# A change to a kernel

A Trainium2 kernel in raw Bass. Each change is traced through the code before it is run; then its result is given, and at the end why.

## The inputs

From the reference program:

~~~python
D_MODEL = 1024
BATCH = 1
SEQ = 256
DEPTH = 2
GDN_HEADS = 4
GDN_DK = 128
GDN_DV = 128
CONV_WIDTH = 4
GDN_CHUNK = 64
ATT_HEADS = 4
ATT_DH = 128
IDX_HEADS = 4
IDX_DH = 64
TOPK_MAX = 256
Q_BLOCK = 128
GLA_HEADS = 4
GLA_DK = D_MODEL // 2 // GLA_HEADS
GLA_DV = D_MODEL // GLA_HEADS
GLA_RANK = 16
GLA_TAU = 16.0
GLA_CHUNK = 64
N_GROUPS = 4
EXPERTS_PER_GROUP = 8
N_EXPERTS = N_GROUPS * EXPERTS_PER_GROUP
TOP_K_EXPERTS = 2
D_EXPERT = 512
MOE_BLOCK = 128
ROPE_THETA = 10000.0
EPS = 1e-6
GDN_QK = GDN_HEADS * GDN_DK
GDN_V = GDN_HEADS * GDN_DV
ATT_W = ATT_HEADS * ATT_DH
EVEN_SPLITS = [GDN_QK, GDN_QK, GDN_V, GDN_V, GDN_HEADS, GDN_HEADS,
               ATT_W, ATT_W, ATT_W, IDX_HEADS * IDX_DH, IDX_DH, IDX_HEADS]
EVEN_IN = int(sum(EVEN_SPLITS))
EVEN_MIX = GDN_V + ATT_W
ODD_SPLITS = [GLA_HEADS * GLA_DK, GLA_HEADS * GLA_DK, GLA_HEADS * GLA_DV,
              GLA_HEADS * GLA_DV, GLA_RANK]
ODD_IN = int(sum(ODD_SPLITS))
ODD_MIX = GLA_HEADS * GLA_DV
def setup_inputs(seed=0):
    out = dict(first_inputs(seed))
    for name, value in second_inputs(seed + 1).items():
        if name != "x":
            out[name + "_2"] = value
    return out
def setup_inputs(seed=0):
    import zlib
    import numpy as np
    out = dict(_drawn_inputs(seed))
    spreads = {}
    factors = {'norm_mix': 2.814,
     'gdn_dt_bias': 8.0,
     'gdn_out_norm': 6.363,
     'gla_b_gate2': 3.718,
     'gla_out_norm': 8.0,
     'router_group_b': 8.0,
     'router_exp_b': 5.638,
     'b_gate_2': 8.0,
     'b_forget_2': 64.0,
     'mla_q_norm_2': 8.0,
     'mla_kv_norm_2': 8.0,
     'conv_b_2': 5.904,
     'conv_ln_g_2': 7.117,
     'conv_ln_b_2': 8.0,
     'b_router_group_2': 8.0,
     'b_router_expert_2': 7.271}
    for name, (base, spread) in spreads.items():
        noise = np.random.default_rng([zlib.crc32(name.encode()), seed]).standard_normal(out[name].shape)
        drawn = base * np.exp(spread * noise) if base else spread * noise
        out[name] = jnp.asarray(drawn.astype(out[name].dtype))
    for name, factor in factors.items():
        out[name] = (out[name] * factor).astype(out[name].dtype)
    return out
~~~

## The kernel

This version passes the check below. Parts that the changes do not touch are left out, as marked.

~~~python
from contextlib import ExitStack
import concourse.bass as bass
import concourse.mybir as mybir
import numpy as np
ALU = mybir.AluOpType
ACT = mybir.ActivationFunctionType
F32 = mybir.dt.float32
I32 = mybir.dt.int32
U32 = mybir.dt.uint32
AX = mybir.AxisListType
P = 128
D = 1024
KD = D // P
S = 256
NT = S // P
H = 4
CH = 64
NCH = S // CH
E = 32
NG, EG = 4, 8
CAP = 64
# ... lines 22 to 25 left out
NR = 6
SLOT = 4096
NP, PART = 8, 3072
# ... lines 29 to 45 left out
    def rotation(half, heads, width, first=0):
# ... lines 47 to 59 left out
    half = np.zeros((P, 2, CH))
# ... lines 61 to 124 left out
class Engine:
# ... lines 126 to 131 left out
    def skip(self, name, n=1):
        base, k = self.seen.setdefault(name, (0, 0))
        self.seen[name] = (base, k + n)
    def due(self, name, n=1):
        if self.loops:
            assert name in self.loops[-1][0] or n == 0, f"{name} in a loop"
        self.skip(name, n)
        return self.value(name)
# ... lines 140 to 171 left out
def build(nc, a, vec_at, vec_w, dense_at, out):
    ctx = ExitStack()
    with ctx:
        slab_words = NR * SLOT + vec_w + 2 * KD * S + 2 * S + 18517
        slab = ctx.enter_context(nc.sbuf_tensor("slab", [P, slab_words], F32))
        psum = ctx.enter_context(nc.psum_tensor("psum", [P, 8, 512], F32))
        sems = {n: ctx.enter_context(nc.semaphore(n)) for n in SIGNALS}
# ... lines 179 to 181 left out
        for s in range(NR):
            sems[f"slot{s}"] = ctx.enter_context(nc.semaphore(f"slot{s}"))
# ... lines 184 to 194 left out
        ring = view(0, NR, SLOT)
        parts = view(0, NP, PART)
# ... lines 197 to 225 left out
        mm = nc.tensor.matmul
        V, A = nc.vector, nc.scalar
        block = ctx.enter_context(nc.Block())
        def sl(s, k, at=0, n=None):
            w = SLOT // k
            return ring[:, s, :].rearrange("p (k n) -> p k n", k=k)[:, :, at:at + (n or w)]
# ... lines 232 to 244 left out
        def dense_fills(name, first=0, last=None):
            at, widths = dense_at[name]
            return [(wd[at + j], widths[j]) for j in range(first, len(widths) if last is None else last)]
# ... lines 248 to 251 left out
            return dense_fills(f"mix2_{l}")
        ADA_FREE = [j + 1 for j in range(ADA_FIRST)]
        EVEN_FREE = [3, 5, 7, 9, 11, 13, 15, 17] + [18 + j for j in range(2 * ADA - ADA_FIRST)] + [39, 41]
# ... lines 255 to 262 stand in the diff
        MIX2_UNITS = 52
        @block.sync
        def _(sp):
            early = max(sum(vec_at[n]) for n in EARLY)
# ... lines 267 to 269 left out
            free = [0] * (NR * SLOT // 1024)
            def wait_free(first, size, until):
                own = range(first // 1024, (first + size) // 1024)
                need = max(free[u] for u in own)
                if need > at[2]:
                    sp.wait_ge(sems["unit_done"], need)
# ... lines 276 to 279 left out
            def fill(f, until):
                first = after(at[0], SLOT)
                wait_free(first, SLOT, until)
                src, n = f
                sp.dma_start(ring[:, first // SLOT, 0:n], src[:, 0:n]).then_inc(sems[f"slot{first // SLOT}"], 16)
# ... lines 285 to 288 left out
            def experts(l, kind):
                pair, triples = a[f"pairs{kind}"][l], a[f"triples{kind}"][l]
                early, ring_fill = len(EARLY_AT), 0
                last = len(PAIR_FREE[kind]) - 1
                def early_fills():
# ... lines 294 to 296 left out
                    sp.dma_start(view(SPREAD[0], 2048), pair[last, :, 0:2048]).then_inc(sems["spread_in"], 16)
                    for j in (4, 5):
                        sp.dma_start(view(SPREAD[j], 512), pair[last, :, 512 * j:512 * j + 512]).then_inc(sems["spread_in"], 16)
                for j in range(last):
# ... lines 301 to 306 stand in the diff
                sp.dma_start(view(first, SLOT - HELD), pair[last, :, HELD:]).then_inc(sems["spread_in"], 16)
                ring_fill += 1
                at[1] += PAIR_UNITS[kind]
                n = TRI_UNITS[kind]
                for i in range(TRI):
                    for j in range(early if i == 0 else 0, n):
# ... lines 313 to 316 left out
                        sp.dma_start(parts[:, first // PART, :], triples[i, j]).then_inc(sems[PART_IN[first // PART]], 16)
# ... lines 318 to 347 left out
        def slot(q):
            first = after(q.at, SLOT)
            s = first // SLOT
            q.at = (first + SLOT) % (NR * SLOT)
            q.e.wait_ge(sems[f"slot{s}"], q.due(f"slot{s}", 16))
            return s
# ... lines 354 to 364 left out
        def accumulate(out_ap, pairs):
            for n, (lhs, rhs) in enumerate(pairs):
                ins = mm(out_ap, lhs, rhs, start=(n == 0), stop=(n == len(pairs) - 1), skip_group_check=True)
            return ins
# ... lines 369 to 382 left out
        def pe_features(u, s, src, c0, first=None, width=512):
# ... lines 384 to 391 left out
            ins.then_inc(sems["unit_done"], 1)
        def pe_tokens(u, s, src, c0, n, tile, k=KD):
            b = u.bank()
            accumulate(psum[:, b, 0:n], [(src[:, i, P * tile:P * tile + P], sl(s, k)[:, i, c0:c0 + n])
                                         for i in range(k)]).then_inc(sems["unit_done"], 1)
        def act_unit(q, b, dst, func=ACT.Copy, n=512, shape=None, **kw):
            q.e.wait_ge(sems["unit_done"], q.due("unit_done"))
            src = psum[:, b % 4, 0:n]
            if shape is not None:
                src = src.rearrange("p (a b) -> p a b", a=shape)
            return A.activation(dst, src, func, **kw).then_inc(sems["lin_read"], 1)
        NSQ = view(A0 + 3200, KD, S)
        def act_squares(q, dst, wait=True):
            for b in range(KD // 2):
# ... lines 406 to 408 left out
                A.activation(dst[:, c, :], xT[:, c, :], ACT.Square, scale=D ** -0.5).then_inc(sems["sq_ready"], 1)
# ... lines 410 to 420 left out
        def act_root(q, dst, src):
            q.e.wait_ge(sems["moment_ready"], q.due("moment_ready"))
            A.activation(dst, src, ACT.Sqrt, bias=EPS6).then_inc(sems["root_ready"], 1)
# ... lines 424 to 426 left out
            V.reciprocal(rstd[:, 0, :], rstd[:, 0, :]).then_inc(sems["dve_step"], 1)
            q.e.wait_ge(sems["dve_step"], q.due("dve_step"))
# ... lines 429 to 432 left out
        def act_shift(q, dst, shift):
            for k in range(KD):
                q.e.wait_ge(sems["scaled_ready"], q.due("scaled_ready"))
                A.activation(dst[:, k, :], dst[:, k, :], ACT.Identity, bias=shift[:, k:k + 1]).then_inc(sems["norm_ready"], 1)
# ... lines 437 to 443 left out
            ins.then_inc(sems["unit_done"], 1)
# ... lines 445 to 453 left out
            q.e.wait_ge(sems["unit_done"], q.due("unit_done"))
# ... lines 455 to 485 left out
        def dve_ada(q, l, steps, first, last):
            q.e.wait_ge(sems["ada_read"], q.due("ada_read", steps))
            j = ADA * l + first // 4
            V.tensor_reduce(mod_raw[:, first:last], ada_parts(j, j + steps), AX.X, ALU.add).then_inc(sems["dve_step"], 1)
            q.e.wait_ge(sems["dve_step"], q.due("dve_step"))
            V.tensor_tensor(modc[:, first:last], mod_raw[:, first:last], v(f"ada_b{l}")[:, first:last], ALU.add).then_inc(sems["dve_step"], 1)
            q.e.wait_ge(sems["dve_step"], q.due("dve_step"))
        def dve_coef(q, half, gain):
            V.scalar_tensor_tensor(out=coef, in0=modc[:, 24 * half + 8:24 * half + 16], scalar=1.0, in1=gain,
                                   op0=ALU.add, op1=ALU.mult).then_inc(sems["dve_step"], 1)
            q.e.wait_ge(sems["dve_step"], q.due("dve_step"))
# ... lines 497 to 504 left out
        def gains(m):
            if m < 2:
                return coef, modc[:, 24:32]
            return v(f"ln1_g_2{m - 2}"), v(f"ln1_b_2{m - 2}")
        def dve_router_weights(q, m, at):
            w, tmp, sums = v(ROUTER[m], KD, NG + E), view(at, KD, NG + E), view(at + 288, 2, NG + E)
            gain, shift = gains(m)
            V.tensor_tensor(tmp, w, along(shift, NG + E), ALU.mult)
            V.tensor_tensor(w, w, along(gain, NG + E), ALU.mult).then_inc(sems["dve_step"], 1)
            q.e.wait_ge(sems["dve_step"], q.due("dve_step"))
# ... lines 515 to 527 left out
        def pe_turn_tokens(q, m, b, turn_banks, rbank):
# ... lines 529 to 537 left out
            for k in (2 * b, 2 * b + 1):
                g = 64 * (k % 2)
                ins = mm(psum[g:g + NG + E, rbank, 0:S], w[:, k, :], xT[:, k, :], start=(b == 0), stop=(b == 3),
                         skip_group_check=True)
# ... lines 542 to 554 left out
            q.e.wait_ge(sems["dve_step"], q.due("dve_step"))
            for t in range(NT):
                ins = V.bn_aggr(spread[:, t, :], stats[:, t].rearrange("p a b -> p (a b)"))
            ins.then_inc(sems["dve_step"], 1)
            q.e.wait_ge(sems["dve_step"], q.due("dve_step"))
            mean, var = spread[:, :, 0], spread[:, :, 1]
            if m < 2:
                V.tensor_tensor(power, mean, mean, ALU.mult).then_inc(sems["dve_step"], 1)
                q.e.wait_ge(sems["dve_step"], q.due("dve_step"))
# ... lines 564 to 569 left out
                ins.then_inc(sems["dve_step"], 1)
                q.e.wait_ge(sems["dve_step"], q.due("dve_step"))
# ... lines 572 to 574 left out
        def act_token_scales(q, m, turn_banks, rbank):
# ... lines 576 to 584 left out
            for t in range(NT):
                for n in range(2):
                    ins = A.activation(xN[:, t, 512 * n:512 * n + 512].rearrange("p (a b) -> p a b", a=2),
                                       banks(turn_banks[2 * n], 2, 2, 512)[:, :, S * t:S * t + S], ACT.Identity,
                                       scale=invs[:, t:t + 1], bias=nmean[:, t:t + 1] if m >= 2 else ZERO)
            ins.then_inc(sems["tokens_ready"], 1)
        def pe_out(q, m, src, early, late, out_banks, turn_banks, weights_at, scales=None):
            w = [slot(q), slot(q)]
            for part in (early, late):
                if part is late:
                    q.e.wait_ge(sems["mix_ready"], q.due("mix_ready"))
                for n, b in enumerate(out_banks):
                    if part is early and n == 2 and m == 1:
                        q.e.wait_ge(sems["fill_read"], q.due("fill_read", 2))
                    for j in range(2):
                        c0 = P * (2 * (n % 2) + j)
# ... lines 601 to 610 left out
                        ins.then_inc(sems["unit_done"], 1)
# ... lines 612 to 619 left out
                q.e.wait_ge(sems["unit_done"], q.due("unit_done"))
# ... lines 621 to 634 left out
            dve_token_stats(q, 3, turn_banks).then_inc(sems["dve_step"], 1)
            dve_token_scales(q, m)
        class Attention:
# ... lines 638 to 652 left out
                                       op0=ALU.mult, op1=op).then_inc(sems["dve_step"], 1)
                q.e.wait_ge(sems["dve_step"], q.due("dve_step"))
                V.tensor_reduce(self.nmax[:, t, :], lg, AX.X, ALU.max, negate=True).then_inc(sems["max_ready"], 1)
            def act_exp(self, q, t):
                q.e.wait_ge(sems["max_ready"], q.due("max_ready"))
                for j in range(H):
                    ins = A.activation(self.lg[:, t, j, :], self.lg[:, t, j, :], ACT.Exp,
                                       bias=self.nmax[:, t, j:j + 1], accum_out=self.sums[:, t, j:j + 1])
# ... lines 661 to 663 left out
                V.reciprocal(self.sums[:, t, :], self.sums[:, t, :]).then_inc(sems["dve_step"], 1)
                q.e.wait_ge(sems["dve_step"], q.due("dve_step"))
# ... lines 666 to 712 left out
            V.tensor_copy(tab_f, tab_pos).then_inc(sems["dve_step"], 1)
            q.e.wait_ge(sems["dve_step"], q.due("dve_step"))
            for j, pos in ((0, 0), (1, 0), (2, 1)):
                V.tensor_scalar(tab_r, tab_f[:, pos, :], inv[:, j:j + 1], None, ALU.mult).then_inc(sems["dve_step"], 1)
                q.e.wait_ge(sems["dve_step"], q.due("dve_step"))
                V.tensor_scalar(tab_k, tab_r, 1.0 / TWO_PI, ROUND, ALU.mult, ALU.add).then_inc(sems["dve_step"], 1)
                q.e.wait_ge(sems["dve_step"], q.due("dve_step"))
                V.tensor_scalar(tab_k, tab_k, ROUND, None, ALU.subtract).then_inc(sems["dve_step"], 1)
                q.e.wait_ge(sems["dve_step"], q.due("dve_step"))
                V.scalar_tensor_tensor(out=tab_r, in0=tab_k, scalar=-C1, in1=tab_r, op0=ALU.mult, op1=ALU.add).then_inc(sems["dve_step"], 1)
                q.e.wait_ge(sems["dve_step"], q.due("dve_step"))
                V.scalar_tensor_tensor(out=tab_r, in0=tab_k, scalar=-C2, in1=tab_r, op0=ALU.mult, op1=ALU.add).then_inc(sems["dve_step"], 1)
                q.e.wait_ge(sems["dve_step"], q.due("dve_step"))
                V.tensor_scalar(tab_arg[:, j, 0, :], tab_r, PI, -PI, ALU.min, ALU.max)
                V.tensor_scalar(tab_r, tab_r, np.pi / 2, None, ALU.add).then_inc(sems["dve_step"], 1)
                q.e.wait_ge(sems["dve_step"], q.due("dve_step"))
                V.tensor_scalar(tab_k, tab_r, PI, -TWO_PI, ALU.is_gt, ALU.mult).then_inc(sems["dve_step"], 1)
                q.e.wait_ge(sems["dve_step"], q.due("dve_step"))
                V.tensor_tensor(tab_r, tab_r, tab_k, ALU.add).then_inc(sems["dve_step"], 1)
                q.e.wait_ge(sems["dve_step"], q.due("dve_step"))
                ins = V.tensor_scalar(tab_arg[:, j, 1, :], tab_r, PI, -PI, ALU.min, ALU.max)
                if j < 2:
                    ins.then_inc(sems["dve_step"], 1)
                    q.e.wait_ge(sems["dve_step"], q.due("dve_step"))
# ... lines 737 to 752 left out
            ins.then_inc(sems["unit_done"], 1)
# ... lines 754 to 757 left out
            ins.then_inc(sems["unit_done"], 1)
# ... lines 759 to 839 left out
                    ins.then_inc(sems["dve_step"], 1)
                    q.e.wait_ge(sems["dve_step"], q.due("dve_step"))
# ... lines 842 to 862 left out
                V.tensor_tensor(x, x, over(c, n), ALU.mult).then_inc(sems["dve_step"], 1)
                q.e.wait_ge(sems["dve_step"], q.due("dve_step"))
                ins = V.tensor_tensor(x, x, t1[:, 0:n, :], ALU.add)
                if i < len(parts) - 1:
                    ins.then_inc(sems["dve_step"], 1)
                    q.e.wait_ge(sems["dve_step"], q.due("dve_step"))
# ... lines 869 to 887 left out
                    V.tensor_scalar(score, relu[t][:, n, :], w, None, ALU.mult).then_inc(sems["dve_step"], 1)
                    q.e.wait_ge(sems["dve_step"], q.due("dve_step"))
                else:
                    V.scalar_tensor_tensor(out=score, in0=relu[t][:, n, :], scalar=w, in1=score,
                                           op0=ALU.mult, op1=ALU.add).then_inc(sems["dve_step"], 1)
                    q.e.wait_ge(sems["dve_step"], q.due("dve_step"))
# ... lines 894 to 896 left out
            ins.then_inc(sems["dve_step"], 1)
            q.e.wait_ge(sems["dve_step"], q.due("dve_step"))
            for n in range(TOPK // 8):
                V.max(best, work).then_inc(sems["dve_step"], 1)
                q.e.wait_ge(sems["dve_step"], q.due("dve_step"))
                V.match_replace(work, best, work, TAKEN).then_inc(sems["dve_step"], 1)
# ... lines 903 to 1306 left out
        def pe_gla_in(q):
            u = Units(q)
            s = slot(q)
            for k in range(KD):
                q.e.wait_ge(sems["norm_ready"], q.due("norm_ready"))
                g = k % 4
                ins = mm(psum[32 * g:32 * g + 32, 5, 0:S], sl(s, KD)[:, 0, 16 * k:16 * k + 32], hT[:, k, :], start=(k < 4), stop=(k >= 4),
                         skip_group_check=True)
# ... lines 1315 to 1354 left out
        def dve_gla_gates(q):
# ... lines 1356 to 1370 left out
            mid, last = c[:, :, CH // 2 - 1], c[:, :, CH - 1]
# ... lines 1372 to 1383 left out
        def act_gla_gates2(q):
# ... lines 1385 to 1388 left out
            A.activation(ebl, ebl, ACT.Exp, scale=1.0 / TAU).then_inc(sems["act_step"], 1)
            q.e.wait_ge(sems["act_step"], q.due("act_step"))
            A.activation(eq, eq, ACT.Exp, scale=1.0 / TAU).then_inc(sems["exp_done"], 1)
# ... lines 1392 to 1470 left out
        def act_gla_out(q):
            act_gla_fill(q, 0)
            q.e.wait_ge(sems["scan_out"], q.due("scan_out", NCH))
            A.activation(gsq, banks(4, 4, 2 * H, S), ACT.Square, scale=S ** -0.5).then_inc(sems["heads_squared"], 1)
# ... lines 1475 to 1531 left out
        xN = view(A0 + 6144, NT, D)
        xg = view(A0 + 8192, KD, P)
# ... lines 1534 to 1538 left out
        gated = view(A0 + 11776, NT, 2, CAP)
# ... lines 1540 to 1562 left out
        over_w13 = view(A0, 2, KD, P)
# ... lines 1564 to 1568 left out
        def pe_ranks(q, rbank):
            q.e.wait_ge(sems["route_done"], q.due("route_done"))
            mm(psum[:, rbank, 128:192], v("cum"), chosen.rearrange("p a b -> p (a b)"), start=True, stop=False,
               skip_group_check=True)
# ... lines 1573 to 1575 left out
        def dve_route(q, m, rbank):
# ... lines 1577 to 1620 left out
            V.tensor_tensor(gated, v("slots").unsqueeze(1).unsqueeze(1).broadcast_to([P, NT, 2, CAP]),
                            along(rank[:, :, 0:2], CAP), ALU.is_equal).then_inc(sems["place_ready"], 1)
# ... lines 1623 to 1648 left out
        def dve_window_gates(q):
            g4 = gate4.rearrange("p t (i g) -> p t i g", g=4)
            V.tensor_copy(g4[:, :, :, 1:], gates[:, :, 2:].rearrange("p t (i g) -> p t i g", g=3))
            V.tensor_tensor(spot[:, :, 2:], gates[:, :, 2:], over(sel[:, 2:], NT), ALU.mult).then_inc(sems["dve_step"], 1)
            q.e.wait_ge(sems["dve_step"], q.due("dve_step"))
# ... lines 1654 to 1662 stand in the diff
            V.tensor_reduce(den, gates, AX.X, ALU.add).then_inc(sems["dve_step"], 1)
            q.e.wait_ge(sems["dve_step"], q.due("dve_step"))
            V.tensor_tensor(den, den, gsum, ALU.mult).then_inc(sems["dve_step"], 1)
            q.e.wait_ge(sems["dve_step"], q.due("dve_step"))
            V.reciprocal(den, den).then_inc(sems["dve_step"], 1)
            q.e.wait_ge(sems["dve_step"], q.due("dve_step"))
# ... lines 1669 to 1674 stand in the diff
            return x[:, :, 4 * i:4 * i + 4] if isinstance(i, int) else x[:, :, bass.ds(4 * i, 4)]
        def dve_place(q, i):
            V.tensor_tensor(place.rearrange("p t (g n) -> p t g n", g=4), v("slots")[:, 0:WIN].unsqueeze(1).unsqueeze(1).broadcast_to([P, NT, 4, WIN]),
                            along(windows_of(rank4, i), WIN), ALU.is_equal).then_inc(sems["place_ready"], 1)
        def dve_gated(q, i):
            V.tensor_tensor(gated.rearrange("p t a b -> p t (a b)").rearrange("p t (g n) -> p t g n", g=4),
# ... lines 1681 to 1683 left out
        def act_route(q):
            q.e.wait_ge(sems["route_pre"], q.due("route_pre"))
            for t in range(NT):
                A.activation(gexp[:, t, :], lg[:, t, E:E + NG], ACT.Exp, bias=ntop[:, t, 0:1], accum_out=gsum[:, t:t + 1])
# ... lines 1688 to 1693 stand in the diff
                ins = accumulate(banks(2, 2, KD, P)[:, k, :], [(xN[:, t, P * k:P * k + P], spots[:, t, :]) for t in range(NT)])
                if k % 4 == 3:
                    ins.then_inc(sems["gathered"], 1)
        def pe_scatter(q, first, last, begin=False):
            for c in range(first, last):
# ... lines 1699 to 1728 stand in the diff
            q.e.wait_ge(sems["hidT_ready"], q.due("hidT_ready"))
            q.e.wait_ge(sems["xg_half"], q.due("xg_half"))
            w = slot(q) if kind == 1 else spread_slot(q)
            for half in range(2):
                if half == 1:
                    pe_turn_gates(q)
                    q.e.wait_ge(sems["xg_ready"], q.due("xg_ready"))
# ... lines 1736 to 1763 left out
        def pe_triple(q, kind, i, begin=False, last=False):
# ... lines 1765 to 1787 left out
            if not last:
                q.e.wait_ge(sems["xg_half"], q.due("xg_half"))
# ... lines 1790 to 1793 left out
            if not last:
                q.e.wait_ge(sems["xg_ready"], q.due("xg_ready"))
            pe_triple_down(q, fc, 1, extra)
        def pe_triple_down(q, fc, half, extra):
            for s in range(fc // 2):
                w = part(q)
                for j in range(2):
                    f = 2 * s + j
                    for g in (1, 2, 3, 0):
                        ins = mm(psum[WIN * g:WIN * g + WIN, 2 + half, :], hidT[:, f, WIN * g:WIN * g + WIN], weights_of(w, j, g, extra),
                                 start=(f == 0), stop=(f == fc - 1), skip_group_check=True)
                ins.then_inc(sems["unit_done"], 1)
        def act_gathered(q, m):
            gain, shift = gains(m)
            q.e.wait_ge(sems["gathered"], q.due("gathered"))
            q.skip("gathered")
# ... lines 1810 to 1815 stand in the diff
            for k in range(KD // 2, KD):
                ins = V.tensor_scalar(xg[:, k, :], banks(3, 1, 4, P)[:, k - 4, :], gain[:, k:k + 1], shift[:, k:k + 1], ALU.mult, ALU.add)
# ... lines 1818 to 1824 stand in the diff
            if not last:
                act_gathered(q, m)
            q.e.wait_ge(sems["hid_turned"], q.due("hid_turned"))
            A.activation(hidT[:, 0:f // P, :], banks(0, 1, f // P, P), ACT.Copy).then_inc(sems["hidT_ready"], 1)
            q.e.wait_ge(sems["unit_done"], q.due("unit_done", down))
            A.activation(ysl[:, 0:512], psum[:, 2, :], ACT.Copy).then_inc(sems["half_ready"], 1)
            q.skip("unit_done", 1 if pair or kind == 2 else 2)
        def dve_hidden(q, kind, units):
            f = 512 if kind == 1 else 256
            q.e.wait_ge(sems["unit_done"], q.due("unit_done", units))
            q.e.wait_ge(sems["silu_ready"], q.due("silu_ready"))
            up = psum[:, 1, :] if kind == 1 else psum[:, 0, f:2 * f]
            V.tensor_tensor(hid[:, 0:f], up, sil[:, 0:f], ALU.mult).then_inc(sems["hid_ready"], 1)
        def dve_gates_turned(q):
# ... lines 1839 to 1845 stand in the diff
        def dve_triple(q, m, kind, i, last=False):
            dve_gated(q, i)
            if not last:
                dve_place(q, i + 1)
            dve_hidden(q, kind, 8 if kind == 1 else 4)
            if not last:
                dve_gathered(q, m)
            dve_gates_turned(q)
            if not (last and kind == 1):
# ... lines 1855 to 1911 left out
        def act_finish(q, m):
# ... lines 1913 to 1918 left out
            A.activation(power, power, ACT.Sqrt, bias=EPS6 if m < 2 else EPS5).then_inc(sems["spread_root"], 1)
# ... lines 1920 to 1929 left out
        def dve_finish(q, m, kind):
# ... lines 1931 to 1950 left out
            scale, centre = psum[:, 4, 0:S], psum[:, 4, S:2 * S]
            if m < 2:
                gain, dst, done = (coef, hT, "scaled_ready") if m == 0 else (v("final"), xT, "norm_ready")
# ... lines 1954 to 1956 left out
            else:
                for b in range(4):
                    x = xT[:, 2 * b:2 * b + 2, :]
                    V.tensor_tensor(x, x, over(scale, 2), ALU.mult).then_inc(sems["dve_step"], 1)
# ... lines 1961 to 1983 left out
        def dve_experts(q, m, kind):
# ... lines 1985 to 1992 left out
            if m >= 2:
                gain = v(f"ln1_g_2{m - 2}")
# ... lines 1995 to 2007 left out
        def pe_over(pe, m, src, fc, gates_turned, first_read, results_read):
            ahead = 1 if m < 2 else 0
            landed = 160
            with pe.If(pe.value_load(flags[0:1, m:m + 1]) > WIN):
# ... lines 2012 to 2020 left out
                with pe.Fori(0, E) as e:
# ... lines 2022 to 2025 left out
                    for f in range(fc):
# ... lines 2027 to 2030 left out
                        ins.then_inc(over_sem(m, "up"), 1)
# ... lines 2032 to 2035 left out
        def act_over(act, m, fc):
            with act.If(act.value_load(flags[0:1, m:m + 1]) > WIN):
                with act.Fori(0, E * fc) as n:
                    act.wait_ge(over_sem(m, "up"), n + 1)
# ... lines 2040 to 2070 left out
        def pool_over(pool, m, fc):
            kind, l = (1, m) if fc == 4 else (2, m - 2)
            pair, triples = a[f"pairs{kind}"][l], a[f"triples{kind}"][l]
            def bring(dst, src):
                pool.dma_start(dst, src).then_inc(over_sem(m, "loaded"), 16)
            pool.wait_ge(sems["windows_ready"], m + 1)
            with pool.If(pool.value_load(flags[0:1, m:m + 1]) > WIN):
                for e in range(2):
                    for f in range(fc):
# ... lines 2080 to 2093 stand in the diff
                with pool.Fori(0, TRI) as i:
                    for g in range(3):
                        for f in range(fc):
                            pool.wait_ge(over_sem(m, "used"), i * (3 * fc) + ((2 + g) * fc + f + 1))
                            for j in range(2):
                                for s in range(4):
                                    c0 = P * f if kind == 1 else 256 * j + P * f
                                    bring(over_w13[:, j, 2 * s:2 * s + 2], blocks(triples[i, (4 * j if kind == 1 else 0) + s])[:, :, g, c0:c0 + P])
                            for half in range(2):
                                at = 8 + 2 * half + f // 2 if kind == 1 else 4 + half
                                bring(over_w2[:, 512 * half:512 * half + 512], blocks(triples[i, at])[:, f % 2, g, :])
        def pe_warm(bank, n):
            for _ in range(n):
                mm(psum[:, bank, :], ident, view(VEC + vec_at["cum64"][0], 512), start=True, stop=True, skip_group_check=True)
        def pe_moe(q, m, src, kind, rbank):
            if m < 2:
                q.skip("scale_ready")
# ... lines 2111 to 2114 left out
                        col = spread[:, t, 0:1] if n == 0 else invs[:, t:t + 1]
                        ins = mm(psum[:, 1, S * n + P * t:S * n + P * t + P], col.broadcast_to([P, P]), ident, start=True, stop=True)
                ins.then_inc(sems["rows_ready"], 1)
# ... lines 2118 to 2130 stand in the diff
            act_experts(q, m, kind)
            act_finish(q, m)
        def dve_moe(q, m, kind, rbank):
# ... lines 2134 to 2136 left out
            if m >= 2:
                q.skip("rows_ready")
# ... lines 2139 to 2170 left out
        def pe_mix2_in(q, l):
# ... lines 2172 to 2179 left out
            for k in range(KD):
                for rows_, c0, n in ((slice(CH, 96), 384, 32), (slice(0, H), 416, H)):
                    ins = mm(psum[rows_, b, S:2 * S], narrow(s, 420)[:, k, c0:c0 + n], xT[:, k, :], start=(k == 0), stop=(k == KD - 1),
                             skip_group_check=True)
# ... lines 2184 to 2223 left out
        def act_mix2_in(q):
# ... lines 2225 to 2240 left out
            A.activation(stat[:, 1, :], psum[:, 7, S:2 * S], ACT.Ln, bias=EPS5, scale=1.0 / 128).then_inc(sems["act_step"], 1)
            q.e.wait_ge(sems["act_step"], q.due("act_step"))
            A.activation(stat, stat, ACT.Exp, scale=-0.5, bias=ZERO).then_inc(sems["rstd_ready"], 1)
# ... lines 2244 to 2277 left out
        def act_fill(q, l, n, bank):
            q.e.wait_ge(sems["unit_done"], q.due("unit_done", n))
            b = w2("b_gate_2", l)
            for i in range(n):
                dc, j = q.filled // 4, q.filled % 4
                ins = A.activation(gts[:, dc, j, :], psum[:, bank, S * i:S * i + S], ACT.Identity,
                                   bias=b[:, j * KD + dc:j * KD + dc + 1])
# ... lines 2285 to 2320 left out
        def pe_sums(q, src, sq, n, bank):
            q.e.wait_ge(sems["sq_ready"], q.due("sq_ready"))
            accumulate(psum[:, bank, S:2 * S], [(ones, src[:, k, :]) for k in range(n)])
            accumulate(psum[:, bank, 0:S], [(ones, sq[:, k, :]) for k in range(n)]).then_inc(sems["moment_ready"], 1)
# ... lines 2325 to 2331 left out
        def act_deviation(q):
            q.e.wait_ge(sems["var_ready"], q.due("var_ready"))
            A.activation(stat[:, 1, :], stat[:, 1, :], ACT.Sqrt, bias=EPS5).then_inc(sems["root_ready"], 1)
# ... lines 2335 to 2385 left out
        def pe_sb(q):
# ... lines 2387 to 2414 left out
            for first in (0, 2):
                for t in range(NT):
                    for h in (first, first + 1):
                        o = branch_out(h)
                        ins = mm(o[:, P * t:], vsf[:, t, CH * h:CH * h + CH], sz[:, h, S * t:S + P * t], start=(t == 0), stop=(t == 1),
                                 skip_group_check=True)
# ... lines 2421 to 2435 left out
        def act_sb(q, l):
            q.e.wait_ge(sems["exp_arg"], q.due("exp_arg"))
            A.activation(sl_, sl_, ACT.Exp, scale=-1.0).then_inc(sems["act_step"], 1)
            q.e.wait_ge(sems["act_step"], q.due("act_step"))
            A.activation(sl_, sl_, ACT.Ln, bias=ONE).then_inc(sems["exp_done"], 1)
# ... lines 2441 to 2453 left out
        def act_forget(q):
            q.e.wait_ge(sems["exp_arg"], q.due("exp_arg"))
            A.activation(lfa, lfa, ACT.Exp, scale=-1.0).then_inc(sems["act_step"], 1)
            q.e.wait_ge(sems["act_step"], q.due("act_step"))
            A.activation(lfa, lfa, ACT.Ln, bias=ONE).then_inc(sems["exp_done"], 1)
# ... lines 2459 to 2509 left out
        def act_merge(q, l):
# ... lines 2511 to 2515 left out
            for j in range(4):
                for n in range(4):
# ... lines 2518 to 2521 left out
                    ins = A.activation(gts[:, j, n, :], psum[:, (2 * j + n // 2) % 4, S * (n % 2):S * (n % 2) + S], ACT.Sigmoid,
                                       bias=b[:, n * KD + 4 + j:n * KD + 5 + j])
# ... lines 2524 to 2551 left out
        def act_mix2(q, l):
# ... lines 2553 to 2556 left out
            A.activation(cysq, cy, ACT.Square, scale=(2 * P) ** -0.5).then_inc(sems["sq_ready"], 1)
# ... lines 2558 to 2663 left out
def dense_blocks(a):
# ... lines 2665 to 2671 left out
    for l in range(2):
# ... lines 2673 to 2675 left out
        branch = [np.concatenate([rows_of(a["w_branch_2"][l, 2 * j + i]) for i in range(2)], 1) for j in range(2)]
# ... lines 2677 to 2681 left out
def expert_blocks(a):
    up = lambda w: np.asarray(w).reshape(2, E, KD, P, 512).transpose(0, 1, 3, 2, 4)
    down = lambda w: np.asarray(w).reshape(2, E, -1, P, D).transpose(0, 1, 3, 2, 4)
    up3 = lambda w: up(w)[:, 2:].reshape(2, TRI, 3, P, 4, 2, 512).transpose(0, 1, 4, 3, 5, 2, 6).reshape(2, TRI, 4, P, PART)
    down3 = lambda w, n: down(w)[:, 2:].reshape(2, TRI, 3, P, n, 2, 2, 512).transpose(0, 1, 6, 4, 3, 5, 2, 7).reshape(2, TRI, 2 * n, P, PART)
    parts = lambda w: up(w)[:, 0:2].reshape(2, 2, P, 2, KD // 2, 512).transpose(0, 3, 2, 1, 4, 5).reshape(2, 2, P, SLOT)
# ... lines 2688 to 2697 stand in the diff
    import concourse.bacc as bacc
    from concourse.bass_utils import run_bass_kernel_spmd
    packed = {**constant_columns(), **parameter_columns(inputs)}
# ... lines 2701 to 2722 left out
~~~

## The check

Each version is built for the chip and then run in the instruction-level simulator with its race detector on. The run must end, and the outputs must be finite and agree with the reference within bounds. A version can fail by a data race, a semaphore race, a deadlock, NaN or inf, wrong values, a read of memory that it has not written, or a refusal by the build. The simulator fills memory that was never written with NaN and refuses most reads of bytes that still belong to an earlier tile.

## Change 1, to the kernel above

~~~diff
--- before.py
+++ after.py
@@ -255,8 +255,8 @@
         EVEN_UNITS = 41
         GLA_FREE = [1, 3, 5, 7, 9, 11, 13, 15, 17]
         GLA_UNITS = 17
-        PAIR_FREE = {1: [1, 2, 3, 4, 5, 6], 2: [1, 2, 4]}
-        PAIR_UNITS = {1: 6, 2: 4}
+        PAIR_FREE = {1: [2, 3, 4, 5, 6, 7], 2: [2, 3, 5]}
+        PAIR_UNITS = {1: 7, 2: 5}
         TRI_UNITS = {1: 12, 2: 6}
         FIRST_SLOT = 2 * SLOT
         MIX2_FREE = [2, 5, 7, 9, 14, 16, 20, 24, 28, 32, 38, 40, 48, 48, 42, 44, 50, 52]
@@ -301,6 +301,9 @@
                     if ring_fill == EARLY_LAST[kind]:
                         early_fills()
                     fill((pair[j], SLOT), at[1] + PAIR_FREE[kind][j])
+                    if j == 0:
+                        start = (at[0] - SLOT) % (NR * SLOT) // 1024
+                        free[start:start + 3] = [at[1] + 1] * 3
                     ring_fill += 1
                 first = at[0]
                 wait_free(first, SLOT - HELD, at[1] + PAIR_FREE[kind][last])
@@ -1654,9 +1657,9 @@
             V.tensor_reduce(g4[:, :, :, 0], spot[:, :, 2:].rearrange("p t (i g) -> p t i g", g=3), AX.X, ALU.add).then_inc(sems["dve_step"], 1)
             q.e.wait_ge(sems["dve_step"], q.due("dve_step"))
         def dve_route2(q, m):
+            dve_gathered_pair(q, m)
             dve_windows(q, m)
             dve_place(q, 0)
-            dve_gathered(q, m)
             q.e.wait_ge(sems["route_exp"], q.due("route_exp"))
             V.tensor_tensor(gates, chosen, ex, ALU.mult).then_inc(sems["dve_step"], 1)
             q.e.wait_ge(sems["dve_step"], q.due("dve_step"))
@@ -1669,6 +1672,7 @@
             V.tensor_tensor(gates, gates, along(den, E), ALU.mult).then_inc(sems["dve_step"], 1)
             q.e.wait_ge(sems["dve_step"], q.due("dve_step"))
             dve_window_gates(q)
+            q.e.wait_ge(sems["gathered"], q.due("gathered", 2))
             V.tensor_tensor(gated, gated, along(gates[:, :, 0:2], CAP), ALU.mult).then_inc(sems["gated_ready"], 1)
             q.skip("gated_ready")
         def windows_of(x, i):
@@ -1688,6 +1692,27 @@
                 ins = A.activation(ex[:, t, :], el[:, t, :], ACT.Exp, bias=ntop[:, t, 1:2])
             ins.then_inc(sems["route_exp"], 1)
         y = banks(4, 4, KD, S)
+        def pe_gather_some(q, spots, first, last):
+            for k in range(first, last):
+                ins = accumulate(pair_columns(k), [(xN[:, t, P * k:P * k + P], spots[:, t, :]) for t in range(NT)])
+            ins.then_inc(sems["gathered"], 1)
+        def pair_columns(k):
+            return psum[:, (2, 3, 5, 6)[k // 2], P * (k % 2):P * (k % 2) + P]
+        def pe_pair_first(q):
+            w = blocks_of_four(slot(q))
+            q.e.wait_ge(sems["xg_half"], q.due("xg_half"))
+            q.e.wait_ge(sems["xg_ready"], q.due("xg_ready"))
+            for k in range(KD // 2):
+                for e in range(2):
+                    ins = mm(psum[CAP * e:CAP * e + CAP, 0, :], xg[:, k, CAP * e:CAP * e + CAP], w[:, k, e, :],
+                             start=(k == 0), stop=False, skip_group_check=True)
+                if k >= KD // 2 - 2:
+                    ins.then_inc(sems["unit_done"], 1)
+                if k == KD // 2 - 2:
+                    pe_gather_some(q, gated.rearrange("p t a b -> p t (a b)"), 6, KD)
+            q.e.wait_ge(sems["xg_half"], q.due("xg_half"))
+        def blocks_of_four(s):
+            return ring[:, s, :].rearrange("p (k e n) -> p k e n", k=KD // 2, e=2)
         def pe_gather(q, spots):
             q.e.wait_ge(sems["place_ready"], q.due("place_ready"))
             for k in range(KD):
@@ -1699,30 +1724,15 @@
                 ins = mm(y[:, c, :], ysl[:, P * c:P * c + P], gatedT, start=begin and c % 2 == 0, stop=False, skip_group_check=True)
             return ins
         def pe_pair(q, kind):
-            if kind == 1:
-                for n in range(2):
-                    for half in range(2):
-                        w = slot(q)
-                        if n == 0 and half == 1:
-                            q.e.wait_ge(sems["xg_ready"], q.due("xg_ready"))
-                        for i in range(KD // 2):
-                            k = half * (KD // 2) + i
-                            for e in range(2):
-                                ins = mm(psum[CAP * e:CAP * e + CAP, n, :], xg[:, k, CAP * e:CAP * e + CAP],
-                                         sl(w, KD)[:, e * (KD // 2) + i, :], start=(k == 0), stop=(k == KD - 1),
-                                         skip_group_check=True)
-                        ins.then_inc(sems["unit_done"], 1)
-            else:
-                for half in range(2):
-                    w = slot(q)
-                    if half == 1:
-                        q.e.wait_ge(sems["xg_ready"], q.due("xg_ready"))
-                    for i in range(KD // 2):
-                        k = half * (KD // 2) + i
-                        for e in range(2):
-                            ins = mm(psum[CAP * e:CAP * e + CAP, 0, :], xg[:, k, CAP * e:CAP * e + CAP], sl(w, KD)[:, e * (KD // 2) + i, :],
-                                     start=(k == 0), stop=(k == KD - 1), skip_group_check=True)
-                    ins.then_inc(sems["unit_done"], 1)
+            pe_pair_first(q)
+            for n, half in ((0, 1), (1, 0), (1, 1)) if kind == 1 else ((0, 1),):
+                w = slot(q)
+                for i in range(KD // 2):
+                    k = half * (KD // 2) + i
+                    for e in range(2):
+                        ins = mm(psum[CAP * e:CAP * e + CAP, n, :], xg[:, k, CAP * e:CAP * e + CAP],
+                                 sl(w, KD)[:, e * (KD // 2) + i, :], start=(k == 0), stop=(k == KD - 1), skip_group_check=True)
+                ins.then_inc(sems["unit_done"], 1)
             pe_gather(q, place)
             fc = 4 if kind == 1 else 2
             pe_turn_hidden(q, fc)
@@ -1810,6 +1820,20 @@
             for k in range(KD // 2):
                 ins = A.activation(xg[:, k, :], banks(2, 1, 4, P)[:, k, :], ACT.Identity, scale=gain[:, k:k + 1], bias=shift[:, k:k + 1])
             ins.then_inc(sems["xg_half"], 1)
+        def act_gathered_pair(q, m):
+            gain, shift = gains(m)
+            for ks in ((0, 1), (4, 5), (6, 7)):
+                q.e.wait_ge(sems["gathered"], q.due("gathered"))
+                for k in ks:
+                    ins = A.activation(xg[:, k, :], pair_columns(k), ACT.Identity, scale=gain[:, k:k + 1], bias=shift[:, k:k + 1])
+                if ks[0] != 4:
+                    ins.then_inc(sems["xg_half"], 1)
+        def dve_gathered_pair(q, m):
+            gain, shift = gains(m)
+            q.e.wait_ge(sems["gathered"], q.due("gathered"))
+            for k in (2, 3):
+                ins = V.tensor_scalar(xg[:, k, :], pair_columns(k), gain[:, k:k + 1], shift[:, k:k + 1], ALU.mult, ALU.add)
+            ins.then_inc(sems["xg_ready"], 1)
         def dve_gathered(q, m):
             gain, shift = gains(m)
             q.e.wait_ge(sems["gathered"], q.due("gathered", 2))
@@ -1818,7 +1842,7 @@
             ins.then_inc(sems["xg_ready"], 1)
         def act_pass(q, m, kind, pair=False, last=False):
             f = 512 if kind == 1 else 256
-            up = 2 if pair else 4
+            up = 3 if pair else 4
             down = (3 if kind == 1 else 1) if pair else (6 if kind == 1 else 1)
             q.e.wait_ge(sems["unit_done"], q.due("unit_done", up))
             A.activation(sil[:, 0:f], psum[:, 0, 0:f], ACT.Silu).then_inc(sems["silu_ready"], 1)
@@ -1839,7 +1863,7 @@
             q.e.wait_ge(sems["gated_turned"], q.due("gated_turned"))
             V.tensor_copy(gatedT, psum[:, 1, 0:S]).then_inc(sems["gatedT_ready"], 1)
         def dve_pair(q, m, kind):
-            dve_hidden(q, kind, 4 if kind == 1 else 2)
+            dve_hidden(q, kind, 5 if kind == 1 else 3)
             dve_gathered(q, m)
             dve_gates_turned(q)
             dve_results(q, 2)
@@ -2080,14 +2104,14 @@
                         pool.wait_ge(over_sem(m, "used"), e * fc + (f + 1))
                         for j in range(2):
                             for s in range(4):
-                                if kind == 1:
-                                    src = pair[2 * j + s // 2].rearrange("p (k n) -> p k n", k=KD)
+                                at = 2 * j + s // 2 if kind == 1 else s // 2
+                                c0 = P * f if kind == 1 else 256 * j + P * f
+                                if at == 0:
+                                    src = pair[at].rearrange("p (k e n) -> p k e n", k=KD // 2, e=2)[:, 2 * (s % 2):2 * (s % 2) + 2, e, c0:c0 + P]
+                                else:
                                     first = 4 * e + 2 * (s % 2)
-                                    bring(over_w13[:, j, 2 * s:2 * s + 2], src[:, first:first + 2, P * f:P * f + P])
-                                else:
-                                    src = pair[s // 2].rearrange("p (k n) -> p k n", k=KD)
-                                    first = 4 * e + 2 * (s % 2)
-                                    bring(over_w13[:, j, 2 * s:2 * s + 2], src[:, first:first + 2, 256 * j + P * f:256 * j + P * f + P])
+                                    src = pair[at].rearrange("p (k n) -> p k n", k=KD)[:, first:first + 2, c0:c0 + P]
+                                bring(over_w13[:, j, 2 * s:2 * s + 2], src)
                         for half in range(2):
                             at = 512 * (4 * e + f) if kind == 1 else D * (2 * e + f) + 512 * half
                             bring(over_w2[:, 512 * half:512 * half + 512], pair[4 + half if kind == 1 else 2, :, at:at + 512])
@@ -2118,13 +2142,14 @@
             pe_warm((1, 1, 3)[min(m, 2)], 4 if m < 2 else 3)
             q.e.wait_ge(sems["tokens_ready"], q.due("tokens_ready"))
             pe_ranks(q, rbank)
-            pe_gather(q, gated.rearrange("p t a b -> p t (a b)"))
-            q.e.wait_ge(sems["xg_half"], q.due("xg_half"))
+            q.e.wait_ge(sems["place_ready"], q.due("place_ready"))
+            pe_gather_some(q, gated.rearrange("p t a b -> p t (a b)"), 0, 4)
+            pe_gather_some(q, gated.rearrange("p t a b -> p t (a b)"), 4, 6)
             pe_finish(q, m, kind, pe_experts(q, m, src, kind))
         def act_moe(q, m, kind, turn_banks, rbank):
             act_token_scales(q, m, turn_banks, rbank)
             act_route(q)
-            act_gathered(q, m)
+            act_gathered_pair(q, m)
             if m >= 2:
                 q.e.wait_ge(sems["rows_ready"], q.due("rows_ready"))
                 A.activation(rstd, psum[:, 1, :].rearrange("p (a b) -> p a b", a=2), ACT.Copy).then_inc(sems["rows_read"], 1)
@@ -2688,10 +2713,11 @@
     half = lambda w: down(w)[:, 0:2].reshape(2, 2, P, 4, 2, 512).transpose(0, 4, 2, 1, 3, 5).reshape(2, 2, P, SLOT)
     both = np.concatenate([np.asarray(a[n]) for n in ("w_exp_gate_2", "w_exp_up_2")], -1)
     two = down(a["w_exp_down_2"])[:, 0:2].reshape(2, 2, P, 2 * D).transpose(0, 2, 1, 3).reshape(2, 1, P, SLOT)
+    first = lambda x: np.concatenate([x[:, 0:1].reshape(2, 1, P, 2, KD // 2, 512).transpose(0, 1, 2, 4, 3, 5).reshape(2, 1, P, SLOT), x[:, 1:]], 1)
     return {
-        "pairs1": np.concatenate([parts(a["exp_w1"]), parts(a["exp_w3"]), half(a["exp_w2"])], 1),
+        "pairs1": np.concatenate([first(parts(a["exp_w1"])), parts(a["exp_w3"]), half(a["exp_w2"])], 1),
         "triples1": np.concatenate([up3(a["exp_w1"]), up3(a["exp_w3"]), down3(a["exp_w2"], 2)], 2),
-        "pairs2": np.concatenate([parts(both), two], 1),
+        "pairs2": np.concatenate([first(parts(both)), two], 1),
         "triples2": np.concatenate([up3(both), down3(a["w_exp_down_2"], 1)], 2),
     }
 def kernel(**inputs):
~~~

### Trace

1. Hunks in order.
   - `PAIR_FREE`, `PAIR_UNITS`: release counts for ring fills, each one higher.
   - `experts` on SP: after fill 0, the first three 1024-word units of that slot are marked free at `at[1] + 1`.
   - `dve_route2`: `dve_gathered_pair` goes first, the old `dve_gathered` goes, and a `gathered` wait of 2 comes before the in-place write of `gated`.
   - New PE functions: `pe_gather_some`, `pair_columns` (banks 2, 3, 5, 6), `pe_pair_first`, `blocks_of_four`.
   - `pe_pair`: first half replaced.
   - New `act_gathered_pair` and `dve_gathered_pair`: `xg`, `xg_half`, `xg_ready`.
   - `act_pass`, `dve_pair`: `unit_done` counts.
   - `pool_over`: source of the first pair block.
   - `pe_moe`, `act_moe`: call sites.
   - `expert_blocks`: block 0 goes from (e k n) to (k e n).

2. `unit_done`, kind 1. `pe_pair_first` increments where `k >= KD // 2 - 2`, so at k=2 and k=3. The loop over (0,1), (1,0), (1,1) adds three, and the down blocks add two: 7 = `PAIR_UNITS[1]`. Kind 2 has 2+1+2 = 5. Fills 0 to 5 are released at 2, 3, 4, 5, 6, 7 and kind 2's at 2, 3, 5, each being the unit of its last read.

3. Consumers. ACT waits `up = 3`: k=2, k=3, then the (0,1) unit, which finishes bank 0, so Silu reads a complete sum. Then `down = 3` brings 6 and the skip of 1 gives 7. Kind 2 goes 3, 4, 5. DVE waits 5 or 3 and `dve_results(q, 2)` presumably takes the other two: 7 or 5. The counts agree on all three.

4. Early release. In (k e n) order one k spans 2*512 = 1024 words, so k=0, 1, 2 fill exactly units 0..2 of the slot. Unit 1 is raised by the last k=2 matmul, and the Trainium skill's TensorE page says MATMULs start and complete in program order, so those reads are over. k=3 sits in unit 3, released at 2. `(at[0] - SLOT) % (NR * SLOT) // 1024` evaluates left to right; with `at[0]` past the fill it is that slot's start, and a start of at most 20 keeps the slice inside 24 entries. The advance of `at[0]` is in a left-out line, though the slot end is the only position consistent with `first = at[0]` used for the last fill.

5. `gathered`. The first gather increments after k=3, after k=5 and after k=7: three. ACT waits one at a time: 1, 2, 3. DVE waits 1 in `dve_gathered_pair` and 2 before `gated`: 3. The later `pe_gather(q, place)` gives two; `act_gathered` takes 1 and skips 1, and `dve_gathered` takes 2. All remain aligned.

6. Does DVE overwrite the one-hot `gated` while PE still gathers columns 6, 7 late? The write follows `q.due("gathered", 2)`, raising DVE's count to 3, which comes after the final gather matmul. Closed by that added line.

7. `xg` readiness. ACT writes k=0,1 and increments `xg_half`; DVE writes 2,3 and increments `xg_ready`. PE waits for both, then reads 0..3. ACT writes 4,5 without an increment, then 6,7 with `xg_half`. ACT is a strict FIFO and the increment sits on the later engine instruction, so PE's closing `xg_half` wait covers 4..7 before the (0,1) block reads them. PE takes two `xg_half` and one `xg_ready`, matching the producers; the removed `xg_half` wait in `pe_moe` and `xg_ready` wait in `pe_pair` both reappear.

8. Could the chain lock? PE offers `gathered` 1 and 2, then needs the slot, ACT's first part and DVE's part. Both parts need only `gathered` 1. DVE meets its part before `dve_windows` and before the wait for 3. PE then runs k=0..2, gathers 6,7 and raises 3. ACT needs 3 before it reaches `rows_read`; no printed PE line up to that increment waits on `rows_read`. The start of `pe_experts` is left out, so no cycle can be shown there.

9. PSUM banks. k=0,1 lie in bank 2, 2,3 in bank 3, 4,5 in bank 5, 6,7 in bank 6. `gathered` 1 comes after both banks 2 and 3, so ACT reads 2, DVE reads 3 and PE moves to 5. ACT reads 5 while PE writes 0 or 6, and reads 6 while PE writes 0. No two engines share a bank. Within each bank the k-even group ends before the k-odd `start` clears bits, so nothing accumulated is lost. The gather between k=2 and k=3 touches bank 6, leaving bank 0's bits set, and k=3 and k=4..7 carry `start=False`. The two experts use partitions 0-63 and 64-127, separate quadrants.

10. Are banks 5 and 6 in use by others? The turn banks are read by ACT before `tokens_ready`, which PE awaits. Ranks go to `rbank`, whose value is left out, as are the reads in `dve_windows`. `y` occupies 4 to 7, but its first `pe_scatter` comes after PE's second `xg_half`, hence after ACT's read of 6. `pe_gather(q, place)` rewrites 2 and 3 only after the same `xg_half` and `xg_ready` waits.

11. Does refilling `xg` for the first triple overwrite operands? ACT and DVE wait for increments of `pe_gather(q, place)`, issued after every pair up matmul. Closed by PE order.

12. Moved DVE order: `dve_windows` can now overlap ACT's writes to `xg` 4..7, formerly DVE's own after it. `xg` covers A0+8192 to 9216, between `xN` and later views; no printed scratch lies inside. The gain and shift sources were written before, as single instructions covering all eight columns.

13. Data layout. `parts` yields [l, half, p, (e k n)]. `first` reshapes block 0 to (2, 1, P, 2, 4, 512) and swaps e and k: shape (2, 1, P, 4, 2, 512), matching `w[:, k, e, :]`. Blocks 1 onwards keep e*4+i, as `sl(w, KD)` reads them. In `pool_over`, `at == 0` arises for s=0,1 (kind 1 only j=0, kind 2 both j), with k 0..1 then 2..3 of expert e and 128 columns at `c0`: destination and source are both [P, 2, 128]. Other cases reduce to the old expression.

14. Legality. `pair_columns(k)` is [128, 128] fp32 within one bank. DVE takes one PSUM tensor plus [P, 1] scalars and writes SBUF; ACT likewise takes pointer scale and bias. Nothing is refused.

15. No printed line gives a fault. The riskiest new accesses are the gather writes to banks 5 and 6; their reuse by `y` is closed by the last `xg_half` wait in `pe_pair_first`, and the residual doubt is the unseen `rbank` and `rows_read` placement. The forecast is that the version passes.

Verdict before the run: it passes the check (chance of passing: 82 in 100).

### Result

The version passed the check.

## Why change 1 passed

A near version failed with a data race:

~~~text
RaceCondition: Single-core race (core 0)
WRITE(slab) without proper synchronization with prior op READ(slab) which is PE instruction #945, but this WRITE is only synchronized with PE instructions through #932.
Prior Instruction I-2061 :  PE Matmult out=[dt.float32@psum_set+3200:[[4096, 128], [1, 128]]] in=[dt.float32@slab_set+47267:[[53208, 128], [1, 128]], dt.float32@slab_set+42531:[[53208, 128], [1, 128]]] start_tensor_calc=True stop_tensor_calc=False tile_size=(128, 128) tile_position=(0, 0) 
[cut]
~~~

From that version to this one:

~~~diff
--- before.py
+++ after.py
@@ -1673,4 +1673,5 @@
             q.e.wait_ge(sems["dve_step"], q.due("dve_step"))
             dve_window_gates(q)
+            q.e.wait_ge(sems["gathered"], q.due("gathered", 2))
             V.tensor_tensor(gated, gated, along(gates[:, :, 0:2], CAP), ALU.mult).then_inc(sems["gated_ready"], 1)
             q.skip("gated_ready")
@@ -1834,5 +1835,4 @@
                 ins = V.tensor_scalar(xg[:, k, :], pair_columns(k), gain[:, k:k + 1], shift[:, k:k + 1], ALU.mult, ALU.add)
             ins.then_inc(sems["xg_ready"], 1)
-            q.skip("gathered", 2)
         def dve_gathered(q, m):
             gain, shift = gains(m)
~~~

The easiest place to break is `gated`. It holds the one-hot placement that PE reads as `spots`, and DVE later multiplies it in place by the gates. `pe_gather_some(..., 6, KD)` now runs late, between the k=2 and k=3 up matmuls. `dve_gathered_pair` waits for only one `gathered`, which covers columns 0 to 3. The added `q.e.wait_ge(sems["gathered"], q.due("gathered", 2))` takes DVE's count from 1 to 3, the increment after column 7, before the write.

The near version had `q.skip("gathered", 2)` instead. That moves the bookkeeping count by the same 2 but emits no wait. Its message names a k=7 read: 3200 = 6*512 + 128 is bank 6 from column 128, where `pair_columns(7)` begins, and `start_tensor_calc=True stop_tensor_calc=False` is t=0. The operand addresses differ by 4736, as `gated` at A0+11776 does from `xN` at A0+6144+896. Two matmuls per column, with three k steps of two between columns 5 and 6, put #932 at the end of column 3, the first `gathered` increment. The printed part of the message does not name the writer. The added wait stands directly before the in-place multiply, which writes the `gated` that this matmul reads, and the DVE writes ahead of that wait are unchanged in the version that passed, so the multiply is the writer that fits.

The rule comes from the message: a write must be synchronized with another engine's last prior read of the same bytes, not merely counted past it.

The trace in hindsight. The forecast was right. Step 6 decided it: it asked exactly whether DVE overwrites `gated` while columns 6 and 7 are gathered, and closed it with the added wait at count 3. Step 15 instead ranked banks 5 and 6 as riskiest, while the near run failed on `gated`. Steps 2 and 3 rested on left-out down blocks and `dve_results`, step 4 on left-out lines of `wait_free`, step 8 on the unseen start of `pe_experts`, step 10 on `rbank`, and step 12 on unprinted scratch and unprinted ranges for writing the shift. The pass settles these doubts for the simulator; no chip run is shown.

To carry over. When part of a gather is moved later than the increment its consumer first waits on, check that any in-place rewrite of the gather's operand emits a real wait for the last increment; a bookkeeping `skip` keeps the counts aligned but orders nothing.
